# A change to a kernel

A Trainium2 kernel in raw Bass. Each change is traced through the code before it is run; then its result is given, and at the end why.

## The inputs

From the reference program:

~~~python
D_MODEL = 2048
BATCH = 1
SEQ = 256
DEPTH = 2
MIX_WIDTH = D_MODEL
RWKV_WIDTH = MIX_WIDTH // 2
RWKV_HEAD = 64
RWKV_HEADS = RWKV_WIDTH // RWKV_HEAD
DECAY_LORA = 64
ICLR_LORA = 64
VRES_LORA = 32
GATE_LORA = 128
ATTN_WIDTH = MIX_WIDTH - RWKV_WIDTH
ATTN_HEAD = 128
ATTN_HEADS = ATTN_WIDTH // ATTN_HEAD
MOBA_BLOCK = 256
MOBA_TOPK = 3
QUERY_CHUNK = 16
ROPE_THETA = 10000.0
D_FF = 4 * D_MODEL
NORM_EPS = 1e-6
LNX_EPS = 64e-5
N_SHIFT = 3 * RWKV_WIDTH + DECAY_LORA + ICLR_LORA + GATE_LORA
N_IN = N_SHIFT + 3 * ATTN_WIDTH
kernel_name = 'hybrid_rwkv7_moba_sandwich'
_drawn_inputs = setup_inputs
def setup_inputs(seed: int = 0) -> dict:
    key = jax.random.key(seed)
    ks = iter(jax.random.split(key, 32))
    nrm = lambda shape, scale: jax.random.normal(next(ks), shape, jnp.float32) * scale
    gain = lambda shape: 1.0 + nrm(shape, 0.05)
    unif = lambda shape: jax.random.uniform(next(ks), shape, jnp.float32)
    L, Lv, C = DEPTH, DEPTH - 1, RWKV_WIDTH
    return {
        'x': nrm((BATCH, SEQ, D_MODEL), 1.0),
        'norm_mix_pre': gain((L, D_MODEL)),
        'norm_mix_post': gain((L, D_MODEL)),
        'norm_mlp_pre': gain((L, D_MODEL)),
        'norm_mlp_post': gain((L, D_MODEL)),
        'w_in': nrm((L, D_MODEL, N_IN), D_MODEL ** -0.5),
        'w_in_vres': nrm((Lv, D_MODEL, VRES_LORA), D_MODEL ** -0.5),
        'shift_mu': unif((L, N_SHIFT)),
        'shift_mu_vres': unif((Lv, VRES_LORA)),
        'decay_w0': nrm((L, C), 0.5),
        'decay_w2': nrm((L, DECAY_LORA, C), 0.5 * DECAY_LORA ** -0.5),
        'iclr_a0': nrm((L, C), 0.5),
        'iclr_a2': nrm((L, ICLR_LORA, C), 0.5 * ICLR_LORA ** -0.5),
        'vres_v0': nrm((Lv, C), 0.5),
        'vres_v2': nrm((Lv, VRES_LORA, C), 0.5 * VRES_LORA ** -0.5),
        'gate_g2': nrm((L, GATE_LORA, C), GATE_LORA ** -0.5),
        'k_k': 0.85 + nrm((L, C), 0.05),
        'k_a': gain((L, C)),
        'r_k': nrm((L, RWKV_HEADS, RWKV_HEAD), 0.1),
        'lnx_gain': gain((L, C)),
        'lnx_bias': nrm((L, C), 0.01),
        'w_out': nrm((L, MIX_WIDTH, D_MODEL), MIX_WIDTH ** -0.5),
        'w_up': nrm((L, D_MODEL, D_FF), D_MODEL ** -0.5),
        'w_down': nrm((L, D_FF, D_MODEL), D_FF ** -0.5),
    }
def setup_inputs(seed=0):
    import zlib
    import numpy as np
    out = dict(_drawn_inputs(seed))
    spreads = {}
    factors = {'k_k': 4.206, 'lnx_bias': 5.364}
    for name, (base, spread) in spreads.items():
        noise = np.random.default_rng([zlib.crc32(name.encode()), seed]).standard_normal(out[name].shape)
        drawn = base * np.exp(spread * noise) if base else spread * noise
        out[name] = __import__('jax').numpy.asarray(drawn.astype(out[name].dtype))
    for name, factor in factors.items():
        out[name] = (out[name] * factor).astype(out[name].dtype)
    return out
~~~

## The kernel

This version passes the check below. Parts that the changes do not touch are left out, as marked.

~~~python
from contextlib import ExitStack
import numpy as np
import concourse.bass as bass
from concourse import mybir
F32 = mybir.dt.float32
F32R = mybir.dt.float32r
I8 = mybir.dt.uint8
ALU = mybir.AluOpType
ACT = mybir.ActivationFunctionType
AX = mybir.AxisListType
P = 128
SEQ = 256
D = 2048
DEPTH = 2
KT = D // P
C = 1024
HEAD = 64
PAIRS = C // P
# ... lines 19 to 22 left out
NCH = SEQ // CHUNK
# ... lines 24 to 31 left out
SK = 4
LEAD = 3
NB = D // 512
OUT_SLOTS = ([(0, 0, 1), (0, 2, 3), (0, 8, 9), (0, 10, 11), (0, 4, 5), (0, 12, 13), (0, 6, 14), (1, 0, 1), (0, 15, 7)]
# ... lines 36 to 72 left out
def trunk(nc, consts, levels, x, norm_mix_pre, norm_mix_post, norm_mlp_pre, norm_mlp_post, w_in, w_in_vres,
          shift_mu, shift_mu_vres, decay_w0, decay_w2, iclr_a0, iclr_a2, vres_v0, vres_v2,
          gate_g2, k_k, k_a, r_k, lnx_gain, lnx_bias, w_out, w_up, w_down, out):
    with ExitStack() as ctx:
        def sb(name, shape, dt=F32):
            return ctx.enter_context(nc.sbuf_tensor("b_" + name, shape, dt))
        def sem(name):
            return ctx.enter_context(nc.semaphore(name))
# ... lines 81 to 87 left out
        hT = sb("hT", [P, KT, 2, SEQ], F32R)
        mT = sb("mT", [P, KT, 2, SEQ], F32R)
        yo = sb("yo", [P, KT, SEQ])
# ... lines 91 to 94 left out
        vf = sb("vf", [P, PAIRS, SEQ])
# ... lines 96 to 102 left out
        sh = sb("sh", [P, 3, SEQ])
# ... lines 104 to 114 left out
        VU = sb("VU", [P, NCH, P])
# ... lines 116 to 125 left out
        qr = sb("qr", [P, 2, SEQ])
        xs = sb("xs", [P, 2, SEQ])
# ... lines 128 to 130 left out
        y2 = xs[:, 0, :].rearrange("p (c f) -> p c f", c=NCH)
        yof = yo[:, :, :].rearrange("p a b -> p (a b)")
        G = yof[:, 0:1024].rearrange("p (c q h t) -> p c q h t", c=NCH, q=2, h=2)
        Z = yof[:, 1024:2560].rearrange("p (l n t) -> p l n t", l=LEVELS, n=4)
        TT = yof[:, 2560:3072].rearrange("p (n t) -> p n t", n=4)
        YT = yof[:, 3072:3328].rearrange("p (n t) -> p n t", n=4)
# ... lines 137 to 145 stand in the diff
        ones = cst[:, C_ONE:C_ONE + P]
        col_shift, col_nshift = cst[:, C_COL:C_COL + 1], cst[:, C_COL + 1:C_COL + 2]
        col_eps, col_lnx = cst[:, C_COL + 2:C_COL + 3], cst[:, C_COL + 3:C_COL + 4]
        dsh = (ta[:, :], kf[:, :], xs[:, 1, :])
        hp = cst[:, C_SCAN:C_SCAN + NCH * (CHUNK + 1)]
        landed = [sem(f"slot{i}_landed") for i in range(ROUND)]
        hi_done = sem("hi_done")
        lo_done = sem("lo_done")
        slot_used = sem("slot_used")
        first_sum = sem("first_sum")
        half_out = sem("half_out")
        tile_out = sem("tile_out")
        up_sum = sem("up_sum")
        up_scaled = sem("up_scaled")
        up_relu = sem("up_relu")
        up_hi = sem("up_hi")
        first_in, const_in, gain_in, prm_in = sem("first_in"), sem("const_in"), sem("gain_in"), sem("prm_in")
        x_in = [[sem(f"x_in_half{u}_block{i}") for i in range(NB)] for u in range(2)]
        stage_clear, lvl_ready, z_reset = sem("stage_clear"), sem("lvl_ready"), sem("z_reset")
# ... lines 165 to 171 stand in the diff
        sq_x, tot_x, root_x, inv_x = sem("sq_x"), sem("tot_x"), sem("root_x"), sem("inv_x")
        x_diag, x_spread, rx_ready = sem("x_diag"), sem("x_spread"), sem("rx_ready")
        h_turned, h_hi, h_lo = sem("h_turned"), sem("h_hi"), sem("h_lo")
        stored = sem("stored")
        l_diff, l_shift, l_tanh, l_ready = sem("l_diff"), sem("l_shift"), sem("l_tanh"), sem("l_ready")
        names = ["lw_in", "pair_done", "diffed", "shifted", "v_kept", "kk_sq", "lora_w", "lora_a", "lora_g", "lora_v",
                 "w_tanh", "a_tanh", "g_out", "v_tanh", "ld_ready", "cum_ready", "e_pos", "e_neg", "e_chunk",
                 "kf_ready", "k2_ready", "af_ready", "v_gate", "v_diff", "v_gated", "v_ready",
                 "t1_ready", "n2_sum", "n2_root", "n2_max", "n2_inv", "kk_ready", "b_ready", "scaled",
                 "bonus_sum", "bonus_ready", "turned", "v_out", "kb_out", "gram_sum", "gram_ready",
                 "n_sum", "z_ready", "yt_ready", "lev_sum", "tt_ready", "akv_sum", "akv_out", "r_sum", "r_out",
                 "u_sum", "u_out", "s_sum", "s_old", "s_out", "y_sum", "rs_out", "y_both", "y_sq", "y_var", "y_root",
                 "y_rinv", "y_norm", "y_turned", "y_gain", "y_bonus", "y_scaled", "y_gated", "y_hi", "col_zero",
                 "swapped", "roped_c", "roped_s", "roped", "va_turned", "va_out", "score_sum", "masked", "smax",
                 "nmax", "expd", "rsum", "probs", "p_turned", "p_out", "o_sum", "o_hi", "o_lo"]
        e = {n: sem("m_" + n) for n in names}
# ... lines 188 to 195 left out
        def runs(l):
            return [(0, 1, "first"), (1, 2, ""), (3, 1, "last")]
# ... lines 198 to 202 left out
        def x_count(m, u, nb):
            return 8 * m + NB * u + nb + 1
        def block_cols(nb):
            return slice(512 * nb, 512 * nb + 512)
# ... lines 207 to 231 left out
        def _(sp):
# ... lines 233 to 259 left out
            for u in range(2):
                for nb in range(NB):
                    sp.dma_start(xt[:, u, block_cols(nb)],
                                 x[0, P * u:P * u + P, block_cols(nb)]).then_inc(x_in[u][nb], 16)
            def late_constants():
                sp.dma_start(cst[:, NFIRST:], consts[:, NFIRST:]).then_inc(const_in, 16)
                sp.dma_start(qr[:, 0, 0:LEVELS * CHUNK // 2], levels).then_inc(const_in, 16)
# ... lines 267 to 314 left out
            for u in range(2):
                for nb in range(NB):
                    sp.wait_ge(x_new, x_count(2 * DEPTH - 1, u, nb))
                    sp.dma_start(out[0, P * u:P * u + P, block_cols(nb)],
                                 xt[:, u, block_cols(nb)]).then_inc(stored, 16)
            sp.wait_ge(stored, 8 * 16)
        @block.gpsimd
        def _(pool):
            stage = VU
# ... lines 324 to 329 left out
            nc.gpsimd.memset(Rb[:, :, :], 0.0).then_inc(e["pair_done"], 1)
# ... lines 331 to 350 left out
            def unit(l, i, n, tiles, after):
                pool.wait_ge(tile_out, tiles - 2)
# ... lines 353 to 355 left out
                pool.wait_ge(e["pair_done"], n + 1)
                pool.wait_ge(tile_out, tiles)
                nc.gpsimd.tensor_tensor(dsh[2], zt[:, 2, 0:SEQ], zt[:, 2, 1:SEQ + 1],
                                        ALU.subtract).then_inc(e["diffed"], 1)
                if l:
                    pool.wait_ge(e["shifted"], 3 * n + 3)
                    nc.gpsimd.tensor_tensor(xs[:, 1:2, :], vf[:, bass.ds(i, 1), :], sh[:, 2:3, :],
                                            ALU.subtract).then_inc(e["v_diff"], 1)
                    pool.wait_ge(e["v_gate"], n + 1 - PAIRS)
                    pool.wait_ge(e["v_diff"], n + 1 - PAIRS)
                    nc.gpsimd.tensor_tensor(xs[:, 1, :], xs[:, 1, :], xs[:, 0, :], ALU.mult).then_inc(e["v_gated"], 1)
                    pool.wait_ge(e["v_gated"], n + 1 - PAIRS)
                    nc.gpsimd.tensor_tensor(sh[:, 2, :], sh[:, 2, :], xs[:, 1, :], ALU.add).then_inc(e["v_ready"], 1)
                pool.wait_ge(e["lora_g"], n + 1)
                if l:
                    pool.wait_ge(e["lora_v"], n + 1 - PAIRS)
                after()
# ... lines 373 to 382 stand in the diff
                    nc.gpsimd.memset(TT, 0.0).then_inc(z_reset, 1)
                else:
                    pool.wait_ge(clears, 3)
                    pool.wait_ge(const_in, 32)
                nc.gpsimd.tensor_copy(Z.rearrange("p l n t -> p (l n) t"),
                                      cst[:, C_ID2:C_ID2 + CHUNK].unsqueeze(1).to_broadcast([P, 4 * LEVELS, CHUNK]))\
                    .then_inc(z_reset, 1)
                k, t = start[l, "pairs"]
                loop(pool, PAIRS - 1, lambda i: unit(l, i, PAIRS * l + i, t + 4 + i * 6,
# ... lines 392 to 403 stand in the diff
            def tick(k, d, j, act, kt, b0, first, last, free=(None, None)):
                r = k % ROUND
                if j == 0:
# ... lines 407 to 409 left out
                for b in range(2):
                    cols = slice(256 * j + P * b, 256 * j + P * b + P)
                    if free[b] is not None:
                        pe.wait_ge(tile_out, free[b])
                    if not last:
                        mm(bank[b0 + b][:, :], whi[r][:, cols], pair, start=first, stop=False)
# ... lines 416 to 420 left out
                if j == SK - 1:
                    m.then_inc(slot_used, 1)
            def group(k, d, tiles, act, b0, after={}):
                free = (None, None) if isinstance(tiles, int) and tiles <= 0 else (tiles - 1, tiles)
                for kt in range(KT):
                    tick(k + kt // SK, d, kt % SK, act, kt, b0, kt == 0, kt == KT - 1,
# ... lines 427 to 429 left out
            def half_tick(k, d, j, u, kt, b0, first, last):
                r = k % ROUND
                if j == 0 and u == 0:
                    pe.wait_ge(hi_done, k + 4 * d + 1)
                    pe.wait_ge(lo_done, k + 4 * d + 1)
                toks, cols = slice(P * u, P * u + P), slice(512 * j, 512 * j + 512)
                mm(bank[b0 + u][:, :], mT[:, kt, 0, toks], whi[r][:, cols], start=first, stop=False)
                mm(bank[b0 + u][:, :], mT[:, kt, 0, toks], wlo[r][:, cols], start=False, stop=False)
                m = mm(bank[b0 + u][:, :], mT[:, kt, 1, toks], whi[r][:, cols], start=False, stop=last)
                if j == 1 and u == 1:
                    m.then_inc(slot_used, 1)
                elif last:
                    m.then_inc(y_half, 1)
            def turn_half(m, p, u):
# ... lines 444 to 449 left out
                if p >= 6:
                    pe.wait_ge(h_lo, KT * m + 2 * (p - 6) + 2)
                for q in range(2):
                    j = 2 * p + q
                    to, block = turn_bank(m, p)[:, SEQ * q + P * u:SEQ * q + P * u + P], xt[:, u, P * j:P * j + P]
                    if m % 2:
                        a = turned(to, block, ident)
                    else:
                        a = mm(to, block, sh[:, 0, P * u:P * u + P], start=True, stop=True)
                if u:
                    a.then_inc(h_turned, 1)
            def first_group(m, k, b0):
# ... lines 462 to 467 left out
                for kt in range(KT):
                    pe.wait_ge(h_lo, KT * m + kt + 1)
                    tick(k + kt // SK, 0, kt % SK, hT, kt, b0, kt == 0, kt == KT - 1)
# ... lines 471 to 473 left out
            def spread(m):
                pe.wait_ge(x_diag, 2 * m + 2)
                mm(mb[0][:, 0:P], ones, sh[:, 0, 0:P], start=True, stop=True)
                mm(mb[0][:, P:2 * P], ones, sh[:, 0, P:2 * P], start=True, stop=True).then_inc(x_spread, 1)
            def pair_ticks(a, b, k, d, tiles):
                for x in range(a, b):
                    g, kt = x // KT, x % KT
                    out = tiles + 2 * (g == 2)
                    tick(k + x // SK, d, x % SK, hT, kt, (2, 0, 2)[g], kt == 0, kt == KT - 1,
                         (None, None) if kt else (out - 1, out))
            def last_ticks(a, b, k, tiles):
                for x in range(a, b):
                    if x < KT:
                        pair_ticks(x, x + 1, k, 0, tiles)
                        continue
# ... lines 489 to 495 stand in the diff
            turned(mb[1][:, 0:P], stage[:, 2, :], ident).then_inc(gain_turned, 1)
            def key_norms(n):
                pe.wait_ge(e["kk_sq"], n + 1)
                mm(mb[3][:, 0:SEQ], blk, rn[:, :], start=True, stop=True).then_inc(e["n2_sum"], 1)
            def mixer(l, i, n, tiles, fill, more=True):
                V = n + 1
                pe.wait_ge(e["pair_done"], V)
# ... lines 503 to 513 left out
                fill(7)
                pe.wait_ge(e["t1_ready"], V)
                if l:
                    pe.wait_ge(e["v_tanh"], V - PAIRS)
                mm(mb[3][:, SEQ:2 * SEQ], blk, t1[:, :], start=True, stop=True).then_inc(e["bonus_sum"], 1)
                fill(8)
                pe.wait_ge(e["w_tanh"], V)
                pe.wait_ge(e["a_tanh"], V)
                if l:
                    pe.wait_ge(e["v_ready"], V - PAIRS)
                pe.wait_ge(e["scaled"], 4 * n + 4)
                pe.wait_ge(tile_out, tiles)
                for u in range(2):
                    mm(bank[0][:, P * u:P * u + P], sh[:, 2, P * u:P * u + P], centre, start=True, stop=True)
                for c in range(NCH - 1):
                    m = turned(bank[1][:, P * c:P * c + P], kb[:, c, :], ident)
                m.then_inc(e["turned"], 1)
# ... lines 531 to 537 left out
                wait_alone(pe, e["bonus_ready"], V)
# ... lines 539 to 563 left out
                for lv in range(LEVELS):
# ... lines 565 to 575 left out
                    if lv == LEVELS - 1:
                        for h in range(2):
                            for c in range(NCH):
                                at = P * (c // 2) + HEAD * h
                                m = mm(mb[3][opp(c), at:at + HEAD], G[nat(c), c, 1 - c % 2, h, :],
                                       VU[nat(c), c, HEAD * h:HEAD * h + HEAD], start=True, stop=True)
                        m.then_inc(e["akv_sum"], 1)
                    fill(2)
                pe.wait_ge(e["akv_out"], V)
                pe.wait_ge(e["tt_ready"], 2 * n + 2)
                for c in range(NCH):
                    u = c // 2
                    if c:
# ... lines 589 to 591 left out
                        fill(1)
# ... lines 593 to 595 left out
                    fill(1)
                    pe.wait_ge(e["u_out"], 2 * NCH * n + 2 * c + 2)
                    if c < NCH - 1:
                        mm(mb[3][:, 384:512], kbT[:, c, :], VU[:, c, :], start=True, stop=True).then_inc(e["s_sum"], 1)
                    m = mm(mb[1][:, P * c:P * c + P], G[:, c, c % 2, :, :].rearrange("p h t -> p (h t)"), VU[:, c, :], start=True, stop=True)
                    if c == NCH - 1:
                        m.then_inc(e["y_sum"], 1)
                    if c == 0:
                        pe.wait_ge(e["roped"], V)
                        mm(mb[2][:, 0:P], qr[:, 0, 0:P], qr[:, 1, 0:P], start=True, stop=True)
                        mm(mb[2][:, P:3 * P], qr[:, 0, P:2 * P], qr[:, 1, :], start=True,
                           stop=True).then_inc(e["score_sum"], 1)
                    elif c < NCH - 1:
                        fill(1)
                pe.wait_ge(e["rs_out"], 4 * n + 4)
                for u in range(2):
                    m = turned(mb[0][:, 256 + P * u:256 + P * u + P], zt[:, 5, 1 + P * u:1 + P * u + P], ident)
                m.then_inc(e["va_turned"], 1)
                if more:
                    key_norms(n + 1)
                pe.wait_ge(e["probs"], V)
                for j in range(3):
                    m = turned(mb[2][:, P * j:P * j + P], sm[:, P * j:P * j + P], ident)
                m.then_inc(e["p_turned"], 1)
                fill(4)
                pe.wait_ge(e["y_both"], 2 * n + 3)
                pe.wait_ge(e["va_out"], V)
# ... lines 623 to 628 stand in the diff
                m.then_inc(e["y_turned"], 1)
                fill(48)
            for l in range(DEPTH):
                k, t = start[l, "lora"]
                first_group(2 * l, k, 2 * (1 - l))
                if l == 0:
                    pe.wait_ge(prm_in, 16 * (8 + 8 + 2))
                    for j in range(2):
                        m = turned(mb[2][:, P * j:P * j + P], stage[:, j, :], ident)
                    m.then_inc(prm_turned, 1)
                if l:
# ... lines 640 to 643 left out
                    for kt in range(KT):
# ... lines 645 to 649 left out
                        if kt == KT - 1:
                            m.then_inc(first_sum, 1)
                        if kt:
                            m = mm(bank[2][:, :], whi[r][:, cols], pair, start=False, stop=kt == KT - 1)
# ... lines 654 to 656 left out
                def first_key_norms():
                    if l:
                        pe.wait_ge(e["pair_done"], PAIRS + 1)
                    key_norms(PAIRS * l)
                group(k + 4, 0, t, hT, 2, {8: first_key_norms})
                def filler(ticks, end):
                    at = [0]
                    def fill(m):
                        ticks(at[0], min(end, at[0] + m))
                        at[0] = min(end, at[0] + m)
                    return fill
# ... lines 668 to 682 stand in the diff
                            pe.wait_ge(*((e["pair_done"], PAIRS * (l + 1) + 1) if j else
                                         (e["o_lo"], PAIRS * (l + 1))))
                        for u in range(2):
                            half_tick(k + s, 0, j, u, kt, 2 * (nb % 2), first and j == 0, s == OUT_END[nb] and j == 1)
                for u in range(2):
                    for s in range(28, 32):
                        for j in range(2):
                            half_tick(k + s, 0, j, u, OUT_SLOTS[s][1 + j], 2, False, s == 31 and j == 1)
                k, t = start[l, "mlp"]
                Y = 40 * l + 8
                for q0, nq, kind in runs(l):
                    def quarter(q):
# ... lines 695 to 699 left out
                        if kind == "first":
# ... lines 701 to 705 left out
                        def down_block(i, odd, whole=KT):
                            pe.wait_ge(tile_out, t + qq * 16 + (16 if odd else 14))
                            pe.wait_ge(y_out, Y + qq * 8 + i * 4 - 2 * (1 - odd))
                            step = lambda u, kt: half_tick(k + 32 + 8 * odd + kt // 2, qq * 16 + i * 4, kt % 2, u, kt,
                                                           2 * odd, kt == 0, kt == KT - 1)
                            for kt in range(whole):
                                if kt == 14 and not odd:
                                    pe.wait_ge(tile_out, t + qq * 16 + 16)
                                for u in range(2):
                                    step(u, kt)
                            for u in range(2):
                                for kt in range(whole, KT):
                                    step(u, kt)
# ... lines 719 to 721 left out
                        if kind == "last":
                            down_turn(0)
                            down_block(1, 0)
                            down_block(1, 1, KT // 2)
# ... lines 726 to 729 left out
        def _(act):
# ... lines 731 to 739 left out
            def halves(k, d, tiles, b0, n=2):
                if not (isinstance(tiles, int) and tiles <= 0):
                    act.wait_ge(tile_out, tiles)
# ... lines 743 to 770 left out
            def x_norm(m, gain, k):
                def tiles(a, b):
                    for kt in range(a, b):
                        act.wait_ge(h_turned, 8 * m + kt // 2 + 1)
                        f(hT[:, kt, 0, :], turned_tile(m, kt), ACT.Copy, scale=gain(kt)).then_inc(h_hi, 1)
# ... lines 776 to 810 left out
            def gain(l, which):
# ... lines 812 to 815 left out
            def mixer(l, i, n, tiles, step, finish, more=True):
# ... lines 817 to 825 left out
                if l:
                    act.wait_ge(e["lora_v"], V - PAIRS)
                    f(xs[:, 0, :], mb[3][:, 0:SEQ], ACT.Tanh, bias=half(HALF + 16), scale=0.5).then_inc(e["v_tanh"], 1)
# ... lines 829 to 832 left out
                step(0)
                act.wait_ge(e["lora_g"], V)
                f(gs[:, :], mb[2][:, 0:SEQ], ACT.Copy).then_inc(e["g_out"], 1)
                step(1)
                step(2)
                act.wait_ge(e["turned"], V)
                for j in range(2):
                    f(VU[sides[j], j::2, :], bank[0][sides[j], 0:2 * P].rearrange("p (u f) -> p u f", u=2),
                      ACT.Copy).then_inc(e["v_out"], 1)
                f(kbT[:, :, :].rearrange("p a b -> p (a b)"), bank[1][:, 0:3 * P], ACT.Copy).then_inc(e["kb_out"], 1)
                step(3)
                step(4)
                for lv in range(1, LEVELS):
# ... lines 846 to 849 left out
                    if lv == 2:
                        step(5)
                    if lv == 3:
                        act.wait_ge(tile_out, tiles + 2)
                        for a, b in ((0, 64), (64, 0)):
                            f(xs[a:a + 64, :, :], zt[b:b + 64, 3:5, 1:SEQ + 1], ACT.Copy).then_inc(e["swapped"], 1)
                    if lv == 4:
                        step(6)
                act.wait_ge(e["akv_sum"], V)
                f(AKV[:, :, :].rearrange("p a b -> p (a b)"), mb[3][:, 0:256], ACT.Copy).then_inc(e["akv_out"], 1)
                for c in range(NCH):
                    if c > 1:
                        act.wait_ge(e["r_out"], (NCH - 1) * n + c)
                        for h in range(2):
                            hs = slice(HEAD * h, HEAD * h + HEAD)
                            f(rS[hs, 1::2, :] if c > 2 else rS[hs, 2:3, :],
                              mb[0][nat(c), :].rearrange("p (c f) -> p c f", c=NCH)[:, c % 2::2, hs] if c > 2
                              else mb[0][nat(c), P * c:P * c + P].unsqueeze(1)[:, :, hs],
                              ACT.Copy).then_inc(e["rs_out"], 1)
                    act.wait_ge(e["u_sum"], NCH * n + c + 1)
                    f(VU[opp(c), c, 0:HEAD], mb[3][0:HEAD, 256:320], ACT.Copy).then_inc(e["u_out"], 1)
                    if c == 0:
                        step(7)
                    if c == 1:
                        finish(1)
                        act.wait_ge(e["nmax"], V)
# ... lines 876 to 881 stand in the diff
                f(vt[:, :, :].rearrange("p a b -> p (a b)"), mb[0][:, 256:512], ACT.Copy).then_inc(e["va_out"], 1)
                act.wait_ge(e["y_both"], 2 * n + 3)
                f(ysq[:, :, :].rearrange("p a b -> p (a b)"), xs[:, 0, :], ACT.Square).then_inc(e["y_sq"], 1)
                act.wait_ge(e["p_turned"], V)
# ... lines 886 to 888 left out
                if more:
                    key_norms(n + 1)
                def attention_hi():
# ... lines 892 to 900 stand in the diff
                step(10)
                act.wait_ge(e["y_gated"], V)
                f(mT[:, bass.ds(i, 1), 0, :], yf[:, :].unsqueeze(1), ACT.Copy).then_inc(e["y_hi"], 1)
# ... lines 904 to 906 left out
            for l in range(DEPTH):
                k, t = start[l, "lora"]
                x_norm(2 * l, gain(l, 0), k)
# ... lines 910 to 922 left out
                key_norms(PAIRS * l)
                hi(k + 6 + LEAD)
                def turn(i):
                    def finish(g):
                        halves(k + 11 + 4 * g, i * 3, t + 4 + 2 * g + i * 6, (2, 2, 0)[g + 1])
                    mixer(l, i, PAIRS * l + i, t + 4 + i * 6, lambda j: hi(k + 8 + j + LEAD, i * 3), finish)
                loop(act, PAIRS - 1, turn)
# ... lines 930 to 932 left out
                mixer(l, PAIRS - 1, PAIRS * l + PAIRS - 1, t + 46,
                      lambda j: hi(k + 92 + j + LEAD) if j < 10 else None, finish, False)
                k, t = start[l, "out"]
                for nb in range(NB):
                    for j in range(9 if nb == 0 else OUT_END[nb - 1] + LEAD + 1, min(OUT_END[nb] + LEAD + 1, 32)):
                        hi(k + j)
                    for u in range(2):
                        act.wait_ge(*((slot_used, k + OUT_END[nb] + 1) if u else (y_half, 20 * l + nb + 1)))
                        y_square(2 * l, nb, u, bank[2 * (nb % 2) + u][:, :])
                        if nb == NB - 1:
# ... lines 943 to 947 left out
                x_norm(2 * l + 1, gain(l, 2), k)
# ... lines 949 to 991 left out
        def _(dve):
# ... lines 993 to 1000 left out
            def sums(tiles, b0, dest, n=2):
                for b in range(n):
                    dve.wait_ge(half_out, tiles + b + 1)
                    tt(dest(b), bank[b0 + b][:, 0:SEQ], xl[:, b, :], ALU.add).then_inc(tile_out, 1)
# ... lines 1005 to 1010 left out
            def x_update(m, u, nb):
                stt(xt[:, u, block_cols(nb)], yt[:, u, block_cols(nb)], nrm[:, 24 + u:25 + u],
                    xt[:, u, block_cols(nb)], ALU.mult, ALU.add).then_inc(x_new, 1)
# ... lines 1014 to 1025 left out
            def x_inverse(m, u):
# ... lines 1027 to 1029 left out
                ts(sh[:, 0, P * u:P * u + P], ident, nrm[:, 26 + u:27 + u], None, ALU.mult).then_inc(x_diag, 1)
            def x_norm(m, gain, k):
                def tiles(a, b):
                    for kt in range(a, b):
                        dve.wait_ge(h_hi, KT * m + kt // 2 * 2 + 2)
# ... lines 1035 to 1081 left out
            def gain(l, which):
# ... lines 1083 to 1097 left out
            def mixer(l, i, n, tiles, step, finish, more=True):
# ... lines 1099 to 1112 left out
                tt(kf[:, :], sh[:, 1, :], kf[:, :], ALU.mult).then_inc(e["k2_ready"], 1)
                dve.wait_ge(e["k2_ready"], V)
                stt(t1[:, :], sh[:, 0, :], col(RK), kf[:, :], ALU.mult, ALU.mult).then_inc(e["t1_ready"], 1)
                step(-1)
                dve.wait_ge(tile_out, tiles)
# ... lines 1118 to 1120 left out
                if l:
                    dve.wait_ge(e["v_tanh"], V - PAIRS)
                    ts(xs[:, 0, :], xs[:, 0, :], 0.5, 0.5, ALU.mult, ALU.add).then_inc(e["v_gate"], 1)
                step(0)
                dve.wait_ge(e["n2_inv"], V)
                stt(rn[:, :], sh[:, 1, :], der(NKK), rn[:, :], ALU.mult, ALU.mult).then_inc(e["kk_ready"], 1)
# ... lines 1127 to 1133 left out
                tt(blocks4(AR[:, :, :])[:, :, 1:3, :], by_chunk(rn[:, :]), of_eP(0), ALU.mult).then_inc(e["scaled"], 1)
                tt(blocks4(AR[:, :, :])[:, :, 0::3, :], by_chunk(sh[:, 0, :]), of_eP(1), ALU.mult)\
                    .then_inc(e["scaled"], 1)
                dve.wait_ge(e["e_neg"], V)
                tt(blocks4(kb[:, :, :])[:, :, 0::3, :], by_chunk(kf[:, :]), by_chunk(flat(eN[:, :, :])), ALU.mult)\
                    .then_inc(e["scaled"], 1)
                dve.wait_ge(e["b_ready"], V)
                tt(blocks4(kb[:, :, :])[:, :, 1:3, :], by_chunk(ta[:, :]), by_chunk(flat(eN[:, :, :])), ALU.mult)\
                    .then_inc(e["scaled"], 1)
                dve.wait_ge(e["bonus_sum"], V)
                if l:
                    dve.wait_ge(e["v_ready"], V - PAIRS)
                tt(t1[:, :], mb[3][:, SEQ:2 * SEQ], sh[:, 2, :], ALU.mult).then_inc(e["bonus_ready"], 1)
# ... lines 1147 to 1166 left out
                for lv in range(1, LEVELS):
# ... lines 1168 to 1174 left out
                    if lv == 3:
                        dve.wait_ge(tile_out, tiles + 2)
# ... lines 1177 to 1180 left out
                        dve.wait_ge(e["bonus_ready"], V)
# ... lines 1182 to 1191 left out
                for h in range(2):
                    dve.wait_ge(e["lev_sum"], LEVELS * (n + 1))
                    for j, half in enumerate(sides):
                        m = tt(TT[half, 1 - j::2, HEAD * h:HEAD * h + HEAD],
                               mb[h][half, 0:P].rearrange("p (a b) -> p a b", a=2),
                               ident[half, half].unsqueeze(1).to_broadcast([CHUNK, 2, CHUNK]), ALU.add)
# ... lines 1198 to 1200 left out
                tt(qr[:, :, :], qr[:, :, :], xs[:, :, :], ALU.add).then_inc(e["roped"], 1)
                dve.wait_ge(e["akv_out"], V)
                dve.wait_ge(e["e_chunk"], V)
                def second_u(c):
                    dve.wait_ge(e["u_sum"], NCH * n + c + 1)
                    nc.vector.tensor_copy(VU[opp(c), c, HEAD:P], mb[3][HEAD:P, 320:384]).then_inc(e["u_out"], 1)
                for c in range(NCH):
# ... lines 1208 to 1211 left out
                    if c == 0:
                        second_u(c)
                        step(6)
# ... lines 1215 to 1217 left out
                    if c == 1:
                        dve.wait_ge(e["score_sum"], V)
# ... lines 1220 to 1226 left out
                    if c == 2:
                        second_u(c)
                        if more:
# ... lines 1230 to 1243 left out
                        finish(1)
                    if c == 2:
                        dve.wait_ge(e["expd"], 2 * n + 2)
# ... lines 1247 to 1252 stand in the diff
                        ts(sm[:, 0:P], sm[:, 0:P], small[:, 14:15], None, ALU.mult)
# ... lines 1254 to 1260 stand in the diff
                    hs = slice(HEAD * h, HEAD * h + HEAD)
                    tt(y2[hs, :, :], mb[1][hs, :].rearrange("p (c f) -> p c f", c=NCH)[:, :, hs], rS[hs, :, :],
                       ALU.add).then_inc(e["y_both"], 1)
                dve.wait_ge(e["y_sq"], V)
# ... lines 1265 to 1269 left out
                for h in range(2):
                    hs = slice(HEAD * h, HEAD * h + HEAD)
                    for j in range(2):
                        tt(yn[sides[j], :, hs], y2[hs, j::2, :],
                           small[hs, 4 + j:8:2].unsqueeze(2).to_broadcast([CHUNK, 2, HEAD]),
                           ALU.mult).then_inc(e["y_norm"], 1)
                def attention_lo():
# ... lines 1277 to 1285 stand in the diff
                dve.wait_ge(e["y_scaled"], V)
                tt(yf[:, :], yf[:, :], t1[:, :], ALU.add).then_inc(e["y_gated"], 1)
                if more:
                    attention_lo()
                step(9)
                if l == 0:
                    dve.wait_ge(e["v_kept"], V)
                dve.wait_ge(e["y_hi"], V)
                tt(mT[:, bass.ds(i, 1), 1, :], yf[:, :].unsqueeze(1), mT[:, bass.ds(i, 1), 0, :].bitcast(F32),
                   ALU.subtract).then_inc(e["pair_done"], 1)
                step(10)
# ... lines 1297 to 1299 left out
            def parameters():
                dve.wait_ge(const_in, 32)
                nc.vector.tensor_copy(flat(lvl[:, :, :]), qr[:, 0, 0:LEVELS * CHUNK // 2]).then_inc(lvl_ready, 1)
# ... lines 1303 to 1316 left out
            for l in range(DEPTH):
                k, t = start[l, "lora"]
                x_norm(2 * l, gain(l, 0), k)
# ... lines 1320 to 1328 left out
                dve.wait_ge(tile_out, t_all)
# ... lines 1330 to 1344 left out
                key_shift(l, 0, PAIRS * l, 0)
                key_shift(l, 0, PAIRS * l, 1)
                key_square(l, 0, PAIRS * l)
                lo(k + 5 + LEAD)
                def turn(i):
                    def finish(g):
                        sums(t + 4 + 2 * g + i * 6, (2, 2, 0)[g + 1], place((1, 2, 0)[g + 1]))
                    def step(j):
                        lo(k + 8 + j + LEAD, i * 3)
                    mixer(l, i, PAIRS * l + i, t + 4 + i * 6, step, finish)
                lo(k + 6 + LEAD)
                loop(dve, PAIRS - 1, turn)
# ... lines 1357 to 1359 left out
                def step(j):
                    if j < 10:
                        lo(k + 92 + j + LEAD)
                mixer(l, PAIRS - 1, PAIRS * l + PAIRS - 1, t + 46, step, finish, False)
                k, t = start[l, "out"]
# ... lines 1365 to 1372 stand in the diff
                            y_total(2 * l, u)
                        tt(yt[:, u, block_cols(nb)], bank[2 * (nb % 2) + u][:, :], gain_row[nb],
                           ALU.mult).then_inc(y_out, 1)
                        if nb == NB - 1:
                            y_inverse(2 * l, u)
                            if u == 0:
                                for b in range(NB):
# ... lines 1380 to 1382 left out
                x_norm(2 * l + 1, gain(l, 2), k)
                for q0, nq, kind in runs(l):
                    def quarter(q):
                        qq = q + q0
                        def up_turn(i, first=False):
                            for g in range(2):
                                splits(k + 4 * g, qq * 16 + i * 2, 3 * (first and g == 0))
                                if first and g == 0:
# ... lines 1391 to 1403 left out
                                for b in range(2):
                                    dve.wait_ge(up_hi, M + b + 1)
                                    at = bass.ds(i * 4 + 2 * g + b, 1)
                                    tt(mT[:, at, 1, :], hid(b).unsqueeze(1), mT[:, at, 0, :].bitcast(F32),
                                       ALU.subtract).then_inc(tile_out, 1)
                        if kind == "first":
# ... lines 1410 to 1424 left out
                            for odd in range(2):
                                for j in range(8):
                                    lo(k + 32 + 8 * odd + j + LEAD, qq * 16 + i * 4)
                                add_block(i, odd)
# ... lines 1429 to 1436 stand in the diff
                            for u in range(2):
                                if last:
                                    add_half(nb // 2, nb % 2, u)
                                    if u and l < DEPTH - 1:
                                        x_total(2 * l + 2, 0, NB)
# ... lines 1442 to 1444 left out
                                tt(yt[:, u, block_cols(nb)], yt[:, u, block_cols(nb)], gain_row[nb],
                                   ALU.mult).then_inc(y_gained, 1)
                                if last:
# ... lines 1448 to 1450 left out
                                    if u == 0:
                                        for b in range(NB):
                                            x_update(2 * l + 1, 0, b)
                        dve.wait_ge(clears, 4 + l)
                        if kind == "last":
                            for nb in range(NB):
# ... lines 1457 to 1460 left out
            for nb in range(NB):
                x_update(2 * DEPTH - 1, 1, nb)
_INS = ["x", "norm_mix_pre", "norm_mix_post", "norm_mlp_pre", "norm_mlp_post", "w_in", "w_in_vres", "shift_mu",
# ... lines 1464 to 1479 left out
~~~

## The check

Each version is built for the chip and then run in the instruction-level simulator with its race detector on. The run must end, and the outputs must be finite and agree with the reference within bounds. A version can fail by a data race, a semaphore race, a deadlock, NaN or inf, wrong values, a read of memory that it has not written, or a refusal by the build. The simulator fills memory that was never written with NaN and refuses most reads of bytes that still belong to an earlier tile. The race detector takes semaphore waits and drains, with what follows from them, as order. Queue order serves between TensorE's matmuls and transposes, except in the row-tile case below; on another engine it does not order a compute instruction's write after an earlier compute instruction's read, whatever the distance. It also counts as data races, when nothing orders them, two engines on one PSUM bank and 32-partition quadrant, reads included; two matmuls from different row tiles of one tiling mode into one bank and quadrant; and two Pool instructions in which different Q7 cores both read or both write the same 16 partitions, the cores being counted from each operand's start partition. A wait on an engine's compute instruction covers its earlier compute instructions. Most reads of SBUF or PSUM bytes last written under another tensor's name are refused, padding included.

## Change 1, to the kernel above

~~~diff
--- before.py
+++ after.py
@@ -137,9 +137,8 @@
         pt = yof[:, 3328:3712]
         yt = yof.rearrange("p (u f) -> p u f", u=2)
         junk = lambda tensor, nb, u: tensor[:, 2 * nb + u, :, :].rearrange("p a t -> p (a t)")
-        gain_row = [xs[:, :, :].rearrange("p a b -> p (a b)"), qr[:, :, :].rearrange("p a b -> p (a b)"),
-                    sh[:, 1:3, :].rearrange("p a b -> p (a b)"),
-                    VU[:, :, :].rearrange("p a b -> p (a b)")]
+        gain_row = [qr[:, :, :].rearrange("p a b -> p (a b)"), sh[:, 1:3, :].rearrange("p a b -> p (a b)"),
+                    VU[:, :, :].rearrange("p a b -> p (a b)"), xs[:, :, :].rearrange("p a b -> p (a b)")]
         ident = cst[:, C_ID:C_ID + P]
         blk = cst[:, C_BLK:C_BLK + P]
         centre = cst[:, C_CEN:C_CEN + P]
@@ -165,7 +164,7 @@
         clears = sem("clears")
         gain_turned, gain_ready = sem("gain_turned"), sem("gain_ready")
         prm_turned, prm_ready, drv_ready = sem("prm_turned"), sem("prm_ready"), sem("drv_ready")
-        gain_row_in = sem("gain_row_in")
+        gain_row_in = [sem(f"gain_row_in_block{i}") for i in range(NB)]
         y_half, y_out, y_gained = sem("y_half"), sem("y_out"), sem("y_gained")
         sq_y, tot_y, root_y, inv_y = sem("sq_y"), sem("tot_y"), sem("root_y"), sem("inv_y")
         x_new = sem("x_new")
@@ -373,10 +372,9 @@
                 if l == 0:
                     pool.wait_ge(e["shifted"], 3 * n + 3)
                     nc.gpsimd.tensor_copy(vf[:, bass.ds(i, 1), :], sh[:, 2:3, :]).then_inc(e["v_kept"], 1)
-            def fetch_gain_row(m, gain):
-                for nb in range(NB):
-                    pool.dma_start(gain_row[nb], gain[block_cols(nb)].unsqueeze(0).to_broadcast([P, 512]))\
-                        .then_inc(gain_row_in, 16)
+            def fetch_gain_row(nb, gain):
+                pool.dma_start(gain_row[nb], gain[block_cols(nb)].unsqueeze(0).to_broadcast([P, 512]))\
+                    .then_inc(gain_row_in[nb], 16)
             for l in range(DEPTH):
                 if l:
                     pool.wait_ge(x_new, 16 * l)
@@ -392,12 +390,26 @@
                                                      lambda: pair_weights(l, i + 1)))
                 unit(l, PAIRS - 1, PAIRS * l + PAIRS - 1, t + 6 * PAIRS - 2,
                      lambda: pair_weights(l + 1, 0) if l < DEPTH - 1 else None)
-                pool.wait_ge(e["o_lo"], PAIRS * (l + 1))
-                pool.wait_ge(e["pair_done"], PAIRS * (l + 1) + 1)
-                fetch_gain_row(2 * l, norm_mix_post[l])
+                n = PAIRS * (l + 1)
+                pool.wait_ge(e["turned"], n)
+                pool.wait_ge(e["bonus_ready"], n)
+                pool.wait_ge(e["scaled"], 4 * n)
+                pool.wait_ge(e["score_sum"], n)
+                if l == 0:
+                    pool.wait_ge(e["v_kept"], n)
+                fetch_gain_row(0, norm_mix_post[l])
+                fetch_gain_row(1, norm_mix_post[l])
+                pool.wait_ge(e["y_sum"], n)
+                fetch_gain_row(2, norm_mix_post[l])
+                pool.wait_ge(e["y_sq"], n)
+                pool.wait_ge(e["y_norm"], 4 * n)
+                fetch_gain_row(3, norm_mix_post[l])
+                pool.wait_ge(e["o_lo"], n)
+                pool.wait_ge(e["pair_done"], n + 1)
                 pool.wait_ge(x_new, 8 * (2 * l + 1))
                 nc.gpsimd.memset(yof, 0.0).then_inc(clears, 1)
-                fetch_gain_row(2 * l + 1, norm_mlp_post[l])
+                for nb in range(NB):
+                    fetch_gain_row(nb, norm_mlp_post[l])
         @block.tensor
         def _(pe):
             mm, turned = nc.tensor.matmul, nc.tensor.transpose
@@ -489,7 +501,11 @@
                     if x == KT:
                         pe.wait_ge(tile_out, tiles)
                     s, j, u = (x - KT) // 4, (x - KT) % 4 // 2, x % 2
-                    half_tick(k + KT // SK + s, 0, j, u, OUT_SLOTS[s][1 + j], 0, x < KT + 2, False)
+                    nb = OUT_SLOTS[s][0]
+                    first = s in (0, 7) and j == 0
+                    if first and nb and u == 0:
+                        pe.wait_ge(tile_out, tiles + 2)
+                    half_tick(k + KT // SK + s, 0, j, u, OUT_SLOTS[s][1 + j], 2 * nb, first, False)
             pe.wait_ge(first_in, 16)
             stage = VU
             pe.wait_ge(gain_in, 64)
@@ -623,6 +639,8 @@
                 pe.wait_ge(e["p_out"], V)
                 mm(mb[1][:, 0:2 * P], vt[:, 0, :], pt[:, 0:2 * P], start=True, stop=False)
                 mm(mb[1][:, P:2 * P], vt[:, 1, :], pt[:, 2 * P:3 * P], start=False, stop=True).then_inc(e["o_sum"], 1)
+                if not more:
+                    fill(3)
                 pe.wait_ge(e["y_norm"], 4 * n + 4)
                 for u in range(2):
                     m = turned(mb[0][:, P * u:P * u + P], yn[:, u, :], ident)
@@ -668,15 +686,13 @@
                 loop(pe, PAIRS - 1, lambda i: mixer(l, i, PAIRS * l + i, t + 4 + i * 6, filler(
                     lambda a, b: pair_ticks(a, b, k + 8, i * 3, t + 4 + i * 6), 48)))
                 mixer(l, PAIRS - 1, PAIRS * l + PAIRS - 1, t + 46, filler(
-                    lambda a, b: last_ticks(a, b, k + 92, t + 46), 40), False)
+                    lambda a, b: last_ticks(a, b, k + 92, t + 46), 48), False)
                 k, t = start[l, "out"]
                 for s, (nb, a, b) in enumerate(OUT_SLOTS[:28]):
                     first = s == [w[0] for w in OUT_SLOTS].index(nb)
-                    if s < 6:
+                    if s < 8:
                         continue
-                    if first and nb == 1:
-                        pe.wait_ge(tile_out, t)
-                    elif first:
+                    if first:
                         pe.wait_ge(y_out, 40 * l + 2 * nb - 2)
                     for j, kt in enumerate((a, b)):
                         if s == 8:
@@ -876,6 +892,8 @@
                         for a, (x0, x1) in enumerate(((0, P), (P, 3 * P))):
                             f(sm[:, x0:x1], sm[:, x0:x1], ACT.Exp, bias=small[:, 10 + a:11 + a], scale=SCALE,
                               accum_out=small[:, 12 + a:13 + a]).then_inc(e["expd"], 1)
+                        if not more:
+                            step(8)
                     if c == 3:
                         f(spare[:, :], col_eps, ACT.Sqrt)
                 act.wait_ge(e["va_turned"], V)
@@ -892,9 +910,10 @@
                     act.wait_ge(e["o_sum"], V)
                     f(mT[:, bass.ds(PAIRS + i, 1), 0, :], mb[1][:, 0:256].unsqueeze(1),
                       ACT.Copy).then_inc(e["o_hi"], 1)
-                if not more:
+                if more:
+                    step(8)
+                else:
                     attention_hi()
-                step(8)
                 step(9)
                 if more:
                     attention_hi()
@@ -1247,6 +1266,8 @@
                         nc.vector.reciprocal(small[:, 14:16], small[:, 12:14]).then_inc(e["rsum"], 1)
                         if more:
                             key_shift(l, i + 1, n + 1, 1)
+                        else:
+                            step(7)
                     if c == 3:
                         second_u(c)
                         dve.wait_ge(e["rsum"], V)
@@ -1254,7 +1275,7 @@
                         ts(sm[:, P:3 * P], sm[:, P:3 * P], small[:, 15:16], None, ALU.mult).then_inc(e["probs"], 1)
                         if more:
                             key_square(l, i + 1, n + 1)
-                        step(7)
+                        step(7 if more else 8)
                 dve.wait_ge(e["y_sum"], V)
                 dve.wait_ge(e["rs_out"], 4 * n + 4)
                 for h in range(2):
@@ -1277,9 +1298,10 @@
                     dve.wait_ge(e["o_hi"], V)
                     tt(mT[:, bass.ds(PAIRS + i, 1), 1, :], mb[1][:, 0:256].unsqueeze(1),
                        mT[:, bass.ds(PAIRS + i, 1), 0, :].bitcast(F32), ALU.subtract).then_inc(e["o_lo"], 1)
-                if not more:
+                if more:
+                    step(8)
+                else:
                     attention_lo()
-                step(8)
                 dve.wait_ge(e["y_turned"], V)
                 dve.wait_ge(e["y_gain"], V)
                 tt(yf[:, :], mb[0][:, 0:SEQ], gs[:, :], ALU.mult).then_inc(e["y_scaled"], 1)
@@ -1365,8 +1387,7 @@
                 for nb in range(NB):
                     for j in range(9 if nb == 0 else OUT_END[nb - 1] + LEAD + 1, min(OUT_END[nb] + LEAD + 1, 32)):
                         lo(k + j)
-                    if nb == 0:
-                        dve.wait_ge(gain_row_in, 64 * (2 * l + 1))
+                    dve.wait_ge(gain_row_in[nb], 32 * l + 16)
                     for u in range(2):
                         dve.wait_ge(sq_y, 16 * l + 2 * nb + u + 1)
                         if nb == NB - 1:
@@ -1429,8 +1450,7 @@
                         def last_block(nb):
                             for j in range(8 if nb < NB - 1 else 5):
                                 lo(k + 32 + 8 * nb + j + LEAD, qq * 16)
-                            if nb == 0:
-                                dve.wait_ge(gain_row_in, 64 * (2 * l + 2))
+                            dve.wait_ge(gain_row_in[nb], 32 * l + 32)
                             last = nb == NB - 1
                             if not last:
                                 add_block(nb // 2, nb % 2)
~~~

### Trace

1. Hunks in order.
- `gain_row` is permuted: block 0 is `qr`, 1 is `sh[:, 1:3]`, 2 is `VU`, 3 is `xs`.
- `gain_row_in` becomes four semaphores, one per block.
- `fetch_gain_row` takes one block. Pool issues the mix rows one by one behind new waits; the `o_lo` and `pair_done` waits move in front of the `memset` of `yof`.
- `last_ticks` covers OUT_SLOTS 0 to 7 (limit 40 to 48), with slot 7 in banks 2 and 3.
- PE gets `fill(3)` after `o_sum` in the last pair; the out loop skips s < 8.
- ACT moves `step(8)` to c == 1 in the last pair. DVE moves `step(7)` to c == 2 and `step(8)` to c == 3.
- The DVE waits become `32 * l + 16` and `32 * l + 32` per block.

2. Semaphore values. Block nb gets +16 for the mix row and +16 for the mlp row per layer. Layer 0: mix 16, mlp 32; layer 1: 48 and 64. The waits give 16, 32, 48, 64. Could two DMAs on one semaphore be in flight together? The mlp fetch follows `pool.wait_ge(x_new, 8 * (2 * l + 1))`, DVE increments that come after its waits on all four mix rows. The layer 1 mix fetch follows `last_block` of layer 0 through `x_new, 16 * l`. One DMA per semaphore at a time, as the Trainium skill's DMA page asks. Three more semaphores: `names` holds 88 and the other printed ones are some tens, against the 256 on the core, of which some are reserved.

3. Row 0 into `qr`. The last pair has V = n, n = 8 then 16. PE reads `qr` in three operands of the score matmuls; the last carries `score_sum`, once per pair. PE waited for `roped`, the DVE write `tt(qr, qr, xs)`. The Pool wait `score_sum, n` therefore covers both. No later printed line of the last pair uses `qr`. Ordered.

4. Row 1 into `sh[:, 1:3]`.
- PE reads `sh[:, 2]` in the `centre` matmuls, before the transposes that carry `turned`: covered by `turned, n`.
- DVE reads `sh[:, 1]` for `k2_ready` and `kk_ready`, both ahead of the fourth `scaled` increment: covered by `scaled, 4 * n`.
- DVE reads `sh[:, 2]` for `bonus_ready`: covered.
- Pool in layer 0 copies `sh[:, 2:3]`: covered by `v_kept, n`. In layer 1 its `v_ready` write is awaited by DVE before `bonus_ready`.
- Next-pair key shifts stand under `if more`.
- The later diagonal use is `sh[:, 0, ...]`, outside the row.

5. Row 2 into `VU`. PE reads it in the `akv`, `s_sum` and y matmuls. The last, c = 3, carries `y_sum`. Writers are ACT and DVE through `u_out`; PE waits for `2 * NCH * n + 2 * c + 2`, both halves of c = 3, before that matmul. `y_sum, n` closes it.

6. Row 3 into `xs`. Late readers are ACT's `Square` of `xs[:, 0]` (`y_sq`) and the four DVE reads of `y2` (`y_norm`, four per pair). Pool waits for `y_sq, n` and `y_norm, 4 * n`. Half 1 is read by `roped`, earlier on DVE; Pool's own reads of it in layer 1 precede `v_ready`, which DVE awaited before `bonus_ready`. ACT's `swapped` writes must precede `roped`; that wait stands in left-out lines the change does not touch. Clean, unless a left-out alias puts another name on these bytes.

7. Does losing `o_lo` and `pair_done` ahead of the fetch unorder anything downstream? DVE's first write of `yt` in the out phase overlays G, Z, TT and `pt`. It waits for `sq_y`, produced by ACT after `y_half` or `slot_used` of slot 8, which PE issues after the whole mixer, and slot 8 itself waits for `o_lo` and `pair_done`. The `memset` of `yof` keeps its three waits. Order stands without the removed chain.

8. Slots 6 and 7 inside the mixer. For x = 40 to 43, s = 6 reads `mT` 6 and 14; x = 44 to 47, s = 7, reads 0 and 1. PE waited for `pair_done, V` at the mixer's start. With the initial memset's increment, that means pairs 0 to 6 of the layer are complete. `attention_lo` of pair 6 is earlier on DVE than its `pair_done`, so `mT` 14 is covered. Pair 7 products (7, 15) remain in slot 8.

9. Banks. s = 7, j = 0 starts banks 2 and 3 with `start=True`, u = 0 waiting for `tile_out, tiles + 2`. The previous users are ticks x < 16 in banks 2 and 3; DVE's two `sums` raise `tile_out` to tiles + 1 and + 2 after reading. ACT itself waits for that value at lv == 3, so it arrives long before x = 44. Ordinary pairs use the same value, `out = tiles + 2`, for their third group in banks 2 and 3. u = 1 follows on PE's queue. Slot 0's start is at s = 0, j = 0, as before (x = 16, 17). In the out loop nb 1's first slot is index 7, skipped, so no second start; nb 2 waits for y_out 2 and nb 3 for 4, matching two increments per block.

10. Slot numbering. Slot s is start+96+s; `hi(k + 92 + j + LEAD)` is start+95+j, so slot s needs step s+1. Slot 6 needs step 7, slot 7 step 8, slot 8 step 9. The out phase resumes at 9. Steps keep their order on both engines: ACT 7, 8, 9; DVE 6, 7, 8, 9.

11. Deadlock question: does ACT's early `step(8)` stall the c loop? It is start+103. The ring's depth and the waits in `hi` are left out; if the depth is LEAD + 1 = 4, it needs slot start+99 used, x = 31 complete. Visible PE fills: 15, 2 per level with 1536/256 = 6 levels (12), then c = 0 one: 28. c = 1 gives three: 31. c = 2 gives two more before PE waits on ACT's c = 2 `u_out`: 33. Hidden fills only raise that. ACT issued `u_out` for c = 1 and `expd` before `step(8)`, and what DVE is shown waiting on up to c = 2 is already issued. So 32 is reached without ACT, and the stall resolves.

12. DVE `step(7)` at c == 2 follows the `expd` wait; ACT's `step(7)` was at c == 0. DVE `step(8)` at c == 3 comes after `probs` and needs ACT's `step(8)`, just shown to finish. PE's `fill(4)` follows `probs`, and slot 6 needs only step 7, already issued. `fill(3)` follows `y_both`, which is after DVE `step(8)`; slot 7 is then available. The fill lies before `y_norm`, and nothing DVE or ACT does up to `y_norm` needs it. Final `fill(48)` completes to 48. No cycle.

13. `fill(3)` writes only `bank[...]` while ACT and DVE read `mb[1]`; ordinary pairs run ticks on `bank[0..3]` beside every `mb` use, consistent with separate banks.

14. Weighing. No fault found in printed lines. The riskiest new access is the Pool DMA of row 1 into `sh[:, 1:3]` in mid-mixer, closed by `scaled, 4 * n`, `bonus_ready, n`, `turned, n` and `v_kept, n`. Residual doubt lies in left-out readers or aliases, and in the ring waits of `hi`. The forecast is a pass.

Verdict before the run: it passes the check (chance of passing: 80 in 100).

### Result

The version passed the check. It also gave the right result on a Trainium2 chip.

## Why change 1 passed

A near version failed with a data race:

~~~text
RaceCondition: Single-core race (core 0)
READ(b_sh) without proper synchronization with prior op WRITE(b_sh) that updates gain_row_in_block1 to 32, but this READ only waited on gain_row_in_block1 >= 16. The prior op is SDMA packets on SWDGE queue 0 (qPoolDynamic) engines 0,1,2,3,4,5,6,7,8,9,10,11,12,13,14,15 (#51 on engine 0).
Prior Instruction I-2012 :  PL DMACopy out=[dt.float32@b_sh_set+256:[[768, 128], [1, 512]]] in=[dt.float32@in_norm_mlp_post_set+512:[[0, 128], [1, 512]]] queue=qPoolDynamic mode=Copy oob_is_err=True cce_op=AluOpType.bypass single_packet=False ant_dge_precooked=False  update:S[gain_row_in_block1]+=16
[cut]
~~~

From that version to this one:

~~~diff
--- before.py
+++ after.py
@@ -1451,6 +1451,5 @@
                             for j in range(8 if nb < NB - 1 else 5):
                                 lo(k + 32 + 8 * nb + j + LEAD, qq * 16)
-                            if nb == 0:
-                                dve.wait_ge(gain_row_in[nb], 32 * l + 32)
+                            dve.wait_ge(gain_row_in[nb], 32 * l + 32)
                             last = nb == NB - 1
                             if not last:
~~~

The easy place to break is DVE's read of the mlp gain rows. `fetch_gain_row` now signals a separate `gain_row_in[nb]` per block, so a wait on block 0 says nothing of blocks 1 to 3. The line that keeps it right is `dve.wait_ge(gain_row_in[nb], 32 * l + 32)`, run for every `nb` in `last_block` before `gain_row[nb]` is multiplied into `yt`.

The near version put that line under `if nb == 0:`. Its message names a read of `b_sh` that "only waited on gain_row_in_block1 >= 16" against I-2012, the `in_norm_mlp_post` copy that raises it to 32. The destination, `b_sh` at offset 256 with 512 elements, is `sh[:, 1:3]`, which is `gain_row[1]`. The 16 is layer 0's mix wait, `32 * l + 16`. The message does not print the reader; it is likely the `tt` with `gain_row[nb]` before `y_gained`, at nb 1.

The old kernel's `nb == 0` guard was sound because one semaphore counted all four rows: 64 × (2l + 2). The Trainium skill's DMA page states the deciding rule: a transfer has landed only at its full increment, and nothing orders DMAs across the engines.

The earlier mix fetches hold by `score_sum`, `scaled`, `bonus_ready`, `turned`, `v_kept`, `y_sum`, `y_sq` and `y_norm`.

The trace in hindsight. The forecast was right. Step 2 decided the point the near version breaks: its values 16, 32, 48, 64 per block recount correctly, but it does not ask whether `last_block` waits for every nb. Step 14 names the mix row into `sh[:, 1:3]` as riskiest instead; that access is indeed closed.

Step 3 is false in "three operands": the two score matmuls read `qr` in four operands. `score_sum` covers all of them. Step 5 leaves out a writer of `VU`: ACT's copies that carry `v_out`. They stand before ACT's `u_out` copies in the same pair, so its conclusion holds. Step 7 says too much of the first write: `yt[:, 0, 0:512]` overlays only part of `G`, and later writes of `yt` reach the rest.

Step 11's ring depth is a guess. Step 13 infers separate banks from ordinary pairs, since the bank definitions are left out. Steps 6 and 9 also rest on left-out lines (`swapped` before `roped`; the last pair's `finish`). The pass settles these for the simulator, and the reported chip run gave the right result.

To carry over. When one semaphore that counts several DMAs is split into one per block, check that each reader waits on its own block's semaphore at that fetch's full value, and that no first-iteration guard from the shared count remains.
